# A change to a kernel

A Trainium2 kernel in Tile. Each change is traced through the code before it is run; then its result is given, and at the end why.

## The inputs

From the reference program:

~~~python
D_MODEL = 2048
BATCH = 1
SEQ = 128
DEPTH = 2
DEC_BATCH = 1
DEC_SEQ = 256
PAST_LEN = 128
GRID_W = 64
HEAD_DIM = 128
N_Q_HEADS = 8
N_KV_HEADS = 2
Q_PER_KV = N_Q_HEADS // N_KV_HEADS
ATT_WIDTH = N_Q_HEADS * HEAD_DIM
KV_WIDTH = N_KV_HEADS * HEAD_DIM
HG_HEADS = 8
HG_DK = 128
HG_DV = 128
HG_KW = HG_HEADS * HG_DK
HG_VW = HG_HEADS * HG_DV
IN_AB = ATT_WIDTH + 2 * KV_WIDTH + 3 * HG_KW + 2 * HG_VW
MIX_WIDTH = ATT_WIDTH + HG_VW
N_AB_LAYERS = (DEPTH + 1) // 2
N_C_LAYERS = DEPTH // 2
POOL_WINDOWS = (2, 4, 8, 16)
POOL_GROUP = D_MODEL // len(POOL_WINDOWS)
D_FF = 4 * D_MODEL
Q_BLOCK = 128
HG_CHUNK = 16
ROPE_THETA = 10000.0
ROPE_HALF = HEAD_DIM // 2
EPS = 1e-6
N_MOD = 6
kernel_name = "hybrid_diffusion_prefix_ctx_step"
_drawn_inputs = setup_inputs
def setup_inputs(seed: int = 0) -> dict:
    key = jax.random.key(seed)
    ks = jax.random.split(key, 24)
    f32 = jnp.float32
    nrm = lambda k, shape, s=1.0: jax.random.normal(k, shape, f32) * s
    return {
        "x_prompt": nrm(ks[0], (BATCH, SEQ, D_MODEL)),
        "x_sample": nrm(ks[1], (DEC_BATCH, DEC_SEQ, D_MODEL)),
        "cache_k": nrm(ks[2], (DEC_BATCH, N_AB_LAYERS, PAST_LEN, N_KV_HEADS, HEAD_DIM)),
        "cache_v": nrm(ks[3], (DEC_BATCH, N_AB_LAYERS, PAST_LEN, N_KV_HEADS, HEAD_DIM)),
        "state_hgrn_fwd": nrm(ks[4], (DEC_BATCH, N_AB_LAYERS, HG_HEADS, HG_DK, HG_DV), 0.5),
        "state_hgrn_bwd": nrm(ks[5], (DEC_BATCH, N_AB_LAYERS, HG_HEADS, HG_DK, HG_DV), 0.5),
        "c": nrm(ks[6], (DEC_BATCH, D_MODEL)),
        "c_ctx": nrm(ks[7], (D_MODEL,)),
        "w_ada": nrm(ks[8], (DEPTH, D_MODEL, N_MOD * D_MODEL), 0.5 * D_MODEL ** -0.5),
        "b_ada": nrm(ks[9], (DEPTH, N_MOD * D_MODEL), 0.01),
        "norm_mix": 1.0 + nrm(ks[10], (DEPTH, D_MODEL), 0.02),
        "norm_mlp": 1.0 + nrm(ks[11], (DEPTH, D_MODEL), 0.02),
        "w_in_ab": nrm(ks[12], (N_AB_LAYERS, D_MODEL, IN_AB), D_MODEL ** -0.5),
        "w_out_ab": nrm(ks[13], (N_AB_LAYERS, MIX_WIDTH, D_MODEL), MIX_WIDTH ** -0.5),
        "q_norm": 1.0 + nrm(ks[14], (N_AB_LAYERS, HEAD_DIM), 0.02),
        "k_norm": 1.0 + nrm(ks[15], (N_AB_LAYERS, HEAD_DIM), 0.02),
        "hg_norm": 1.0 + nrm(ks[16], (N_AB_LAYERS, HG_DV), 0.02),
        "lb_raw": nrm(ks[17], (2, DEPTH + 1, HG_KW), 0.5),
        "w_pool": nrm(ks[18], (N_C_LAYERS, len(POOL_WINDOWS), POOL_GROUP, POOL_GROUP), POOL_GROUP ** -0.5),
        "pool_scale": 1.0 + nrm(ks[19], (N_C_LAYERS, D_MODEL), 0.1),
        "w_mlp_in": nrm(ks[20], (DEPTH, D_MODEL, D_FF), D_MODEL ** -0.5),
        "w_mlp_out": nrm(ks[21], (DEPTH, D_FF, D_MODEL), D_FF ** -0.5),
        "final_norm": 1.0 + nrm(ks[22], (D_MODEL,), 0.02),
    }
def setup_inputs(seed=0):
    import zlib
    import numpy as np
    out = dict(_drawn_inputs(seed))
    spreads = {}
    factors = {'cache_k': 6.935,
     'cache_v': 5.714,
     'state_hgrn_fwd': 21.756,
     'state_hgrn_bwd': 21.61,
     'norm_mix': 2.977,
     'norm_mlp': 4.92,
     'q_norm': 8.0,
     'k_norm': 7.897,
     'hg_norm': 8.0,
     'final_norm': 8.057,
     'pool_scale': 7.8}
    for name, (base, spread) in spreads.items():
        noise = np.random.default_rng([zlib.crc32(name.encode()), seed]).standard_normal(out[name].shape)
        drawn = base * np.exp(spread * noise) if base else spread * noise
        out[name] = __import__('jax').numpy.asarray(drawn.astype(out[name].dtype))
    for name, factor in factors.items():
        out[name] = (out[name] * factor).astype(out[name].dtype)
    return out
~~~

## The kernel

This version passes the check below. Parts that the changes do not touch are left out, as marked.

~~~python
from contextlib import ExitStack
import numpy as np
import concourse.bass as bass
import concourse.tile as tile
from concourse import mybir
from concourse._compat import with_exitstack
F32 = mybir.dt.float32
F32R = mybir.dt.float32r
U8 = mybir.dt.uint8
AF = mybir.ActivationFunctionType
ALU = mybir.AluOpType
PSUM = bass.MemoryType.PSUM
DRAM = bass.MemoryType.DRAM
AX = mybir.AxisListType
P = 128
D = 2048
KC = D // P
T = 384
TP = 128
TS = 256
STREAMS = ((0, 0, TP), (1, TP, TS))
DFF = 8192
HEADS = 8
EPS = 1e-6
WINDOWS = (2, 4, 8, 16)
BAND = P + max(WINDOWS) // 2
ATT_SCALE = P ** -0.5
LEVELS = (1, 2, 4, 8, 16, 32, 64)
COL_Q, COL_K, COL_V = 0, 1024, 1280
COL_HQ, COL_ZF, COL_ZB, COL_HI, COL_HG = 1536, 2560, 3584, 4608, 5632
SH1, SC1, G1, SH2, SC2, G2 = range(6)
FIRST = (((0,) * 4, (1,) * 4), (1, 1, 1, 1, 0, 0, 0, 1), (0, 1, 1, 1, 0, 1, 0, 1), (0, 1, 1, 1, 0, 1, 0, 1))
SPLIT_RING = 5
AHEAD = 4
PSRD = 2.4
LEAD = 6
WARM = (4, 3, 7)
WARM_START = 8
HY1 = 4.0
HY = (3.1, 3.1, 2.5, 3.1)
ED = 2.0
# ... lines 42 to 47 stand in the diff
    ident = np.eye(P, dtype=f)
    t = np.arange(P)
    masks = np.zeros((P, 1 + len(LEVELS), P), f)
    masks[:, 0] = ident
    for n, b in enumerate(LEVELS):
        same = (t[:, None] // (2 * b)) == (t[None, :] // (2 * b))
        other = (t[:, None] // b) != (t[None, :] // b)
        masks[:, n + 1] = same & other
    half = 64
    inv = (f(10000.0) ** (-np.arange(0, half, 2, dtype=f) / f(half))).astype(f)
    tok = np.arange(TS)
    ar = (tok // 64).astype(f)[:, None] * inv
    ac = (tok % 64).astype(f)[:, None] * inv
    ang = np.concatenate([ar, ar, ac, ac], axis=-1).astype(f)
    rope = np.stack([np.cos(ang).T, np.sin(ang).T], axis=1).astype(f)
    rot = np.zeros((P, P), f)
    for m in range(P):
        if (m // 32) % 2 == 0:
            rot[m + 32, m] = -1.0
        else:
            rot[m - 32, m] = 1.0
    sel = np.zeros((P, 6 + 2 * HEADS - 1), f)
    for v in range(2):
        sel[v::32, v] = 1.0
    for j in range(4):
        sel[32 * j, 2 + j] = 1.0
    sel[:, 6 + HEADS - 1] = 1.0
    fold = np.zeros((P, 2, 32), f)
    for b in range(4):
        for v in range(2):
            for j in range(4):
                for n in range(4):
                    fold[b * 32 + v * 16 + j * 4 + n, 0, v * 16 + b * 4 + n] = 1.0
    for b in range(2):
        for v in range(2):
            for n in range(8):
                fold[b * 16 + v * 8 + n, 1, v * 16 + b * 8 + n] = 1.0
    pool = np.zeros((P, len(WINDOWS), T + BAND), f)
    for g, w in enumerate(WINDOWS):
        for off, length in ((0, TP), (TP, TS)):
            full = np.zeros((length, length), f)
            for j in range(length):
                lo = min(max(j - w // 2, 0), length)
                hi = min(max(j + w - w // 2, 0), length)
                full[lo:hi, j] = f(1.0) / f(hi - lo)
                full[j, j] -= f(1.0)
            if length == TP:
                pool[:, g, :TP] = full
            else:
                pool[:, g, TP:T] = full[:P]
                pool[:, g, T:] = full[P:, TS - BAND:]
    return {"mats": np.concatenate([ident, rot, fold.reshape(P, -1), sel], axis=1),
            "tables": np.concatenate([masks.reshape(P, -1), rope.reshape(P, -1)], axis=1), "band": pool}
def view(base, dims, extra=0):
    return bass.AP(tensor=base.tensor, offset=base.offset + extra,
                   ap=[list(base.ap[0])] + [list(d) for d in dims])
class Model:
    def __init__(self, ctx, tc, a):
        self.ctx, self.tc, self.nc, self.a = ctx, tc, tc.nc, a
# ... lines 107 to 112 stand in the diff
        self.items.append({"kind": "w", "src": src, "shape": shape, "proc": proc, "pre": pre})
    def a_unit(self, src, shape, proc):
        self.items.append({"kind": "a", "src": src, "shape": shape, "proc": proc, "pre": None, "half": {}})
    def load(self, n):
        if n >= len(self.items) or "raw" in self.items[n] or self.items[n]["kind"] == "r":
            return
        it = self.items[n]
        raw = it.get("pool", self.raw_pool).tile([P, 2048], F32, name="raw", tag="raw")
        k = it["shape"][0]
        dst = raw.rearrange("p (k c) -> p k c", k=k)
        eng = self.nc.gpsimd if it.get("queue") else self.nc.sync
        eng.dma_start(dst[:, :k // 2] if it.get("one") else dst, it["src"])
        it["raw"] = raw
    def split_hi(self, j):
        n, half = divmod(j, 2)
        if n >= len(self.items) or j <= self.done_split:
            return
        it = self.items[n]
        if it["kind"] == "w" and n < self.n_start and not (it.get("one") and half):
            if self.live == SPLIT_RING:
                return
            self.live += 1
        self.done_split = j
        if it["kind"] == "r":
            return
        self.load(n)
        if it.get("one") and half:
            return
        k, c = it["shape"]
        raw = it["raw"][:, half * 1024:(half + 1) * 1024]
        if it["kind"] == "a":
            it["half"][half] = raw.rearrange("p (k c) -> p k c", k=k // 2)
            if "pool" not in it:
                it["proc"](half, it["half"][half])
            return
        sp = self.split_pool.tile([P, 2, 1024], F32R, name="sp", tag="sp")
        self.nc.scalar.activation(sp[:, 0], raw, AF.Copy)
        self.lows.append((sp, raw))
        it.setdefault("sp", {})[half] = sp.rearrange("p s (k c) -> p s k c", k=k // 2)
    def split_lo(self):
        while self.lows:
            sp, raw = self.lows.pop(0)
            self.nc.vector.tensor_tensor(sp[:, 1], raw, sp[:, 0].bitcast(F32), op=ALU.subtract)
    def flush(self):
        while self.pend:
            self.pend.pop(0)()
    def task(self, queue, gen, delay=0.0):
        self.queues[queue].append([gen, self.now + delay])
    def later_on(self, fn):
# ... lines 162 to 164 left out
        self.task("e", gen(), ED)
    def advance(self, q):
# ... lines 167 to 169 left out
        except StopIteration:
            q.pop(0)
# ... lines 172 to 178 left out
    def drain(self, *names):
        for name in names:
            while self.queues[name]:
                self.advance(self.queues[name])
    def drain_bg(self):
        self.drain("e", "h", "q")
    def run(self):
        self.done_split = -1
        self.lows = []
        self.live = 0
        for n in (0, 1, 2, 4, 3, 5):
            self.load(n)
        last_a = max(n for n, it in enumerate(self.items) if "pool" in it) - 3
        real = [it["kind"] == "w" and not (it.get("one") and half) for it in self.items for half in range(2)]
        for j in range(2 * len(self.items)):
# ... lines 194 to 210 left out
            it = self.items[n]
            if it["kind"] == "r":
                if half == 0:
                    self.flush()
                    if it["pre"]:
                        it["pre"]()
                    self.split_lo()
                    self.tick(0.0)
                    it["proc"](0, it["of"]["sp"][0])
                    self.live -= 1
                continue
            if it["kind"] == "a" or (it.get("one") and half):
                self.split_lo()
                if "pool" in it:
                    self.flush()
                    it["proc"](half, it["half"][half])
                continue
            if half == 0 and it["pre"]:
                self.flush()
                it["pre"]()
# ... lines 231 to 233 left out
            it["proc"](half, it["sp"][half])
            self.live -= n < self.n_start and not it.get("again")
# ... lines 236 to 246 left out
    def job(self, w, r0, c0, nk, mov, evac, pre=None, tail=False):
        st = {}
        nc = self.nc
        def make(u):
            def proc(half, sp):
                if u == 0 and half == 0:
                    st["ps"] = [self.acc.tile([P, 512], F32, name="acc", tag="acc") for _ in range(2)]
                g0 = u * 8 + half * 4
                if tail and u == nk - 1 and half == 1:
# ... lines 256 to 264 left out
                    self.pend.append(lambda: evac(st["ps"], (1,)))
# ... lines 266 to 268 left out
                if u == nk - 1 and half == 1:
                    self.pend.append(lambda: evac(st["ps"]))
# ... lines 271 to 280 left out
    def acc_pair(self):
        return [self.acc.tile([P, 512], F32, name="acc", tag="acc") for _ in range(2)]
    def start_units(self, w, specs, pre=None):
        tiles = {}
        def make(q, n):
            def proc(half, sp):
# ... lines 287 to 289 left out
                if q == 3:
                    self.pend.append(lambda: specs[n][1](tiles[n]))
            return proc
        return [self.quarter(w, specs[n][0], q, make(q, n), pre) for q in range(4) for n in range(len(specs))]
    def first_units(self, w, specs):
        tiles = {}
# ... lines 296 to 306 left out
        def make(s, n):
            def proc(half, sp):
                if n < 4:
                    tiles[n] = self.acc_pair()
                elif s == 0:
                    tiles[n] = [self.ps_s.tile([P, 512], F32, name="acc", tag="s"),
                                self.ps_bg.tile([P, 512], F32, name="acc", tag="bg")]
# ... lines 314 to 316 left out
                if n < 4:
                    self.pend.append(lambda: put_aside(s, n))
                elif s == last:
                    self.pend.append(lambda: specs[n][1](tiles[n]))
# ... lines 321 to 329 left out
        for s in range(last):
            units[5 * s]["pre"] = lambda: self.drain("f")
        units[5 * last]["pre"] = self.open_mix
        return units
    def job_tok(self, w, c0, evac):
        st = {}
        nc = self.nc
        def make(u):
            def proc(half, sp):
                if u == 0 and half == 0:
                    st["ps"] = [self.acc.tile([P, 512], F32, name="acc", tag="acc") for _ in range(3)]
# ... lines 341 to 352 left out
                if u == 1 and half == 1:
                    self.pend.append(lambda: evac(st["ps"]))
            return proc
        for u in range(2):
            src = w[u * 1024:(u + 1) * 1024, c0:c0 + 256].rearrange("(k p) c -> p k c", p=P)
            self.w_unit(src, (8, 256), make(u))
    def h_mov(self, kc):
        return self.hh[:, kc], self.hl[:, kc]
    def part(self, layer, which):
        return self.mods[:, layer * 6 + which]
    def ada_done(self, layer, which, chunk0, n, ps):
        nc = self.nc
        dst = self.part(layer, which)[:, chunk0:chunk0 + n]
        b = self.b_t[:, layer * 96 + which * 16 + chunk0:layer * 96 + which * 16 + chunk0 + n]
        nc.vector.tensor_tensor(dst, ps, b.unsqueeze(2).to_broadcast([P, n, 2]), op=ALU.add)
        if which in (SC1, SC2):
            g0 = (0 if which == SC1 else 32) + layer * 16 + chunk0
            g = self.gain_t[:, g0:g0 + n].unsqueeze(2).to_broadcast([P, n, 2])
            nc.vector.scalar_tensor_tensor(dst, dst, 1.0, g, op0=ALU.add, op1=ALU.mult)
        if which == G1 and layer == 1:
            g = self.gain_t[:, 80 + chunk0:80 + chunk0 + n].unsqueeze(2).to_broadcast([P, n, 2])
            nc.vector.tensor_tensor(dst, dst, g, op=ALU.mult)
    def ada_pe(self, layer, which, block, each=None, then=None):
        nc = self.nc
        st = {}
        c0 = which * D + block * 512
        def make(u):
            def proc(half, raw):
                if u == 0 and half == 0:
                    st["ps"] = self.ps_a.tile([P, 512], F32, name="psa", tag="a")
                for k in range(2):
                    kc = u * 4 + half * 2 + k
                    j = kc % 4
                    nc.tensor.matmul(st["ps"][32 * j:32 * j + 32], self.cpad[:, kc], raw[:, k],
                                     start=(u == 0), stop=(u == 3))
                if each:
                    each(2 * u + half)
                if layer == 0 and which in (SH1, SC1):
                    self.tick(0.5)
                if u == 3 and half == 1:
                    if layer == 0 and which in (SH1, SC1):
                        self.drain("f")
                    rows = self.small.tile([P, 512], F32, name="adarow", tag="adarow")
                    nc.scalar.activation(rows, st["ps"], AF.Copy)
                    if layer == 0 and which in (SH1, SC1):
                        self.task("f", finish(rows), PSRD)
                        if block == 0:
# ... lines 400 to 411 stand in the diff
            for i in range(4):
                nc.tensor.matmul(ps[:, i], rows[:, i * P:(i + 1) * P], self.sel[:, 0:2], start=True, stop=True)
            self.ada_done(layer, which, block * 4, 4, ps)
            if then:
                then()
            yield 0.0
        for u in range(4):
            src = self.a["w_ada"][layer, u * 512:(u + 1) * 512, c0:c0 + 512].rearrange("(k p) c -> p k c", p=P)
            self.a_unit(src, (4, 512), make(u))
            if layer == 0 and which in (SH1, SC1):
                self.items[-1]["pool"] = self.ada_pool
    def ada_first(self, which, part, each, then=None):
        nc = self.nc
        st = {}
        c0 = which * D + part * 256
        def make(u):
            def proc(half, raw):
                if u == 0 and half == 0:
                    st["ps"] = self.ps_a.tile([P, 512], F32, name="psa", tag="a")
                for k in range(4):
                    kc = u * 8 + half * 4 + k
                    nc.tensor.matmul(st["ps"][32 * k:32 * k + 32, :256], self.cpad[:, kc], raw[:, k],
                                     start=(kc < 4), stop=(kc >= 12))
                each(2 * u + half)
                self.tick(0.5)
                if u == 1 and half == 1:
                    self.drain("f")
                    rows = self.small.tile([P, 512], F32, name="adarow", tag="adarow")
                    nc.scalar.activation(rows[:, :256], st["ps"][:, :256], AF.Copy)
                    self.task("f", finish(rows), PSRD)
                    if part == 0:
                        self.drain("f")
            return proc
        def finish(rows):
            ps = self.ps_bg.tile([P, 2, 2], F32, name="psr", tag="bg")
            for i in range(2):
                nc.tensor.matmul(ps[:, i], rows[:, i * P:(i + 1) * P], self.sel[:, 0:2], start=True, stop=True)
            self.ada_done(0, which, part * 2, 2, ps)
            if then:
                if part == 0:
                    self.keep_busy(WARM_START)
                then()
            yield 0.0
        for u in range(2):
            src = self.a["w_ada"][0, u * 1024:(u + 1) * 1024, c0:c0 + 256].rearrange("(k p) c -> p k c", p=P)
            self.a_unit(src, (8, 256), make(u))
            self.items[-1]["pool"] = self.ada_pool
    def ada_fold(self, layer, which, n, k, folded):
        ps = self.ps_bg.tile([P, 32], F32, name="psr", tag="bg")
        self.nc.tensor.matmul(ps, folded[:k], self.fold[:k, n], start=True, stop=True)
        self.ada_done(layer, which, 0, KC, ps.rearrange("p (v k) -> p k v", v=2))
        yield 0.0
    def ada_dve(self, layer, which, block):
        nc = self.nc
        st = {}
        c0 = which * D + block * 1024
        def make(u):
# ... lines 469 to 475 stand in the diff
                        nc.vector.tensor_scalar(st["acc"][:, v], raw[:, 0], s, None, op0=ALU.mult)
                    else:
                        nc.vector.scalar_tensor_tensor(st["acc"][:, v], raw[:, 0], s, st["acc"][:, v],
                                                       op0=ALU.mult, op1=ALU.add)
                if kc == KC - 1:
                    self.task("f", finish(), 4.0)
# ... lines 482 to 490 stand in the diff
                    nc.tensor.matmul(psr[32 * j:32 * j + 32], self.ones[:, :32],
                                     st["acc"][:, v, cb * 512:(cb + 1) * 512], start=True, stop=True)
            rows = self.small.tile([P, 512], F32, name="adarow", tag="adarow")
            nc.scalar.activation(rows, psr, AF.Copy)
            at = block * 16
            nc.gpsimd.dma_start(folded[at:at + 16], rows[0::32].rearrange("j (n c) -> j n c", n=4))
            yield 6.0
            if block == 1:
                yield from self.ada_fold(layer, which, 1, 32, folded)
        for u in range(8):
            src = self.a["w_ada"][layer, u * 256:(u + 1) * 256, c0:c0 + 1024].rearrange("(k p) c -> p k c", p=P)
            self.a_unit(src, (2, 1024), make(u))
    def setup(self):
        nc, tc, ctx, a = self.nc, self.tc, self.ctx, self.a
        pool = lambda name, **k: ctx.enter_context(tc.tile_pool(name=name, **k))
        cp = self.cp = pool("const", bufs=1)
        self.small = pool("small", bufs=1)
        self.raw_pool = pool("rawp", bufs=RAW_RING)
        self.split_pool = pool("splitp", bufs=SPLIT_RING)
        self.hpool = pool("hp", bufs=1)
        self.acc = pool("acc", bufs=4, space=PSUM)
        self.ps_bg = pool("psbg", bufs=2, space=PSUM)
        self.ps_s = pool("pss", bufs=1, space=PSUM)
        self.ps_a = pool("psa", bufs=1, space=PSUM)
        dram = pool("spill", bufs=1, space=DRAM)
        self.x_spill = dram.tile([P, 3, D], F32, name="x_spill")
        self.x_kept = [dram.tile([P, KC, T], F32, name="x_kept") for _ in range(2)]
        self.early = ctx.enter_context(ExitStack())
        self.O = self.early.enter_context(tc.tile_pool(name="early", bufs=1, side="right")).tile(
            [P, HEADS, T], F32, name="O")
        self.start_ctx = ExitStack()
        sp = self.start_ctx.enter_context(tc.tile_pool(name="start", bufs=1, side="right"))
        self.tmp = sp
        self.ada_pool = self.start_ctx.enter_context(tc.tile_pool(name="adap", bufs=4, side="right"))
        mats = cp.tile([P, 2 * P + 64 + 6 + 2 * HEADS - 1], F32, name="mats")
        nc.sync.dma_start(mats, a["mats"])
        self.ident, self.rot, self.sel = mats[:, :P], mats[:, P:2 * P], mats[:, 2 * P + 64:]
        self.fold = mats[:, 2 * P:2 * P + 64].rearrange("p (n m) -> p n m", n=2)
        self.ones = cp.tile([P, P], F32, name="ones")
        nc.gpsimd.memset(self.ones, 1.0)
        self.eps = cp.tile([P, 1], F32, name="eps")
        nc.gpsimd.memset(self.eps, EPS)
# ... lines 533 to 548 left out
        def turn(out, t):
            n = out.shape[1]
            ps = self.ps_bg.tile([P, P], F32, name="pvec", tag="bg")
            nc.tensor.transpose(ps[:, :n], t, self.ident[:n, :n])
            nc.vector.tensor_copy(out, ps[:, :n])
        line = lambda x: x.rearrange("(n p) -> n p", p=P)
# ... lines 555 to 603 left out
    def spread_x(self):
        ps = self.ps_bg.tile([P, T], F32, name="pbc", tag="bg")
        self.spread(ps, self.ss)
# ... lines 607 to 621 left out
    def turn_x(self, kc):
        nc = self.nc
        x = self.xt[:, :, kc * P:(kc + 1) * P]
        ps = self.ps_bg.tile([P, 3, P], F32, name="px", tag="bg")
# ... lines 626 to 642 left out
    def make_h(self, *args):
        for _ in self.making(*args):
            pass
    def making(self, chunks, xn, sh, sc, act=False):
        nc = self.nc
        prev = None
        for n, kc in enumerate(list(chunks) + [None]):
# ... lines 650 to 675 left out
    def square_into(self, kcs, late=False):
        nc = self.nc
        add = self.nc.vector.tensor_tensor
        for kc in kcs:
            sq = self.sqp.tile([P, T], F32, name="sq", tag="sq", bufs=3)
            nc.scalar.activation(sq, self.x[:, kc], AF.Square)
            self.sqs.append(sq)
        if kcs[0] < 2 and len(self.sqs) == 2:
            self.sqacc = self.sqp.tile([P, T], F32, name="sqacc", tag="sqacc", bufs=1)
            add(self.sqacc, self.sqs.pop(0), self.sqs.pop(0), op=ALU.add)
        while kcs[0] > 1 and len(self.sqs) > (late or kcs[-1] == KC - 1):
            add(self.sqacc, self.sqacc, self.sqs.pop(0), op=ALU.add)
    def norm(self):
# ... lines 689 to 691 left out
        for b in range(3):
            for n, t in enumerate([self.sqacc] + self.sqs):
# ... lines 694 to 701 left out
        self.spread(pb, r)
        self.keep_busy(WARM[2])
        return pb
    def keep_busy(self, n):
        if n:
            ps = self.ps_bg.tile([P, P], F32, name="busy", tag="bg")
            for _ in range(n):
                self.nc.tensor.matmul(ps, self.ident, self.ident, start=True, stop=True)
    def spread(self, out, r):
        for b in range(3):
            self.nc.tensor.matmul(out[:, b * P:(b + 1) * P], r[:, b:b + 1].to_broadcast([P, P]), self.ident,
                                  start=True, stop=True)
# ... lines 714 to 719 left out
    def norm_h(self, layer, sh, sc):
        xn = self.normed(self.norm())
        self.new_h()
        self.task("h", self.keep_x(layer), 4.0)
        making = self.making(range(KC), xn, self.part(layer, sh), self.part(layer, sc), 1)
        for n in (6, 3, 3, 2, 2, 1):
            for _ in range(n):
# ... lines 727 to 733 left out
    def hgrn_jobs(self, pair, between=None):
        nc = self.nc
        w = self.a["w_in_ab"][0]
        st = {}
        def evac_z(d):
            def go(ps):
                if d == 0:
                    st["f"] = [self.hg.tile([P, 2, T], F32, name="f", tag="f", bufs=3) for _ in range(2)]
                sig = [self.sig() for _ in range(2)]
# ... lines 743 to 751 left out
        def evac_q(ps):
            st["q"] = [self.hg.tile([P, T], F32, name="hq", tag="hq", bufs=2) for _ in range(2)]
            sig = [self.sig() for _ in range(2)]
# ... lines 755 to 760 left out
        def evac_i(ps):
            self.drain("e", "h")
# ... lines 763 to 768 left out
            for o in range(2):
                self.task("h", self.hgrn_head(2 * pair + o, o, st), 1.5)
            self.task("h", self.hgrn_norm(pair))
        c = pair * 256
        specs = [(COL_ZF + c, evac_z(0)), (COL_ZB + c, evac_z(1)), (COL_HQ + c, evac_q)]
        if pair == 0:
            first = self.first_units(w, specs + [(COL_Q + 256 * p, self.q_evac(p)) for p in range(2)])
            for part in range(2):
                keep, self.items = self.items, []
                for which in (SC1, SH1):
                    each = lambda i, part=part, o=4 * (which == SH1): self.first_work(part, i + o)
                    self.ada_first(which, part, each, (lambda part=part: self.first_h(2 * part, 2 * part + 2))
                                   if which == SH1 else None)
                now, self.items = self.items, keep
                for it, n in zip(now, FIRST[0][part]):
                    self.items += first[:n]
                    del first[:n]
                    self.items.append(it)
            self.items.append(first.pop(0))
            for b in range(1, 4):
                keep, self.items = self.items, []
                for which in (SC1, SH1):
                    each = lambda i, b=b, o=8 * (which == SH1): self.start_work(b, i + o)
                    self.ada_pe(0, which, b, each, (lambda b=b: self.first_h(4 * b, 4 * b + 4))
                                if which == SH1 else None)
                now, self.items = self.items, keep
                for it, n in zip(now, FIRST[b]):
                    self.items.append(it)
# ... lines 797 to 805 left out
    def hgrn_head(self, h, o, st):
# ... lines 807 to 814 left out
        for d, at in ((0, 0), (1, 3)):
            nc.vector.tensor_scalar(A[:, at * T:(at + 1) * T], f[:, d], -1.0, 1.0, op0=ALU.mult, op1=ALU.add)
# ... lines 817 to 828 left out
        ps = self.ps_bg.tile([P, 3, P], F32, name="pl", tag="bg")
# ... lines 830 to 833 left out
        for n, b in enumerate(LEVELS):
            pl = self.ps_bg.tile([P, 3, P], F32, name="pl", tag="bg")
# ... lines 836 to 838 left out
            for at, par in ((0, 1), (2 * T + b, 0)):
                x = view(base, [[2 * b, T // b], [1, b]], at)
# ... lines 841 to 850 left out
        ps = self.ps_bg.tile([P, 4, P], F32, name="pl", tag="bg")
# ... lines 852 to 860 left out
        po = self.ps_bg.tile([P, 3, P], F32, name="po", tag="bg")
# ... lines 862 to 869 left out
        pt = self.ps_bg.tile([P, 2, P], F32, name="pst", tag="bg")
# ... lines 871 to 880 left out
    def hgrn_norm(self, pair):
# ... lines 882 to 885 left out
        for h in (2 * pair, 2 * pair + 1):
# ... lines 887 to 889 left out
            pb = self.ps_bg.tile([P, T], F32, name="pbh", tag="bg")
# ... lines 891 to 893 left out
    def gate_jobs(self, pair):
        nc = self.nc
        def evac(ps):
            sig = [self.sig() for _ in range(2)]
# ... lines 898 to 911 left out
    def q_evac(self, p):
        nc = self.nc
        def go(ps):
            sq = [self.hg.tile([P, T], F32, name="qsq", tag="qsq", bufs=2) for _ in range(2)]
# ... lines 916 to 918 left out
            self.task("q", rest(sq), QD)
        def rest(sq):
            pr = self.ps_bg.tile([P, 2, 3, 2], F32, name="pqs", tag="bg")
# ... lines 922 to 931 left out
    def qk_evac(self, dst, gain, new_k=False):
        nc = self.nc
        def go(ps):
            for o in range(2):
                nc.scalar.activation(dst[:, o], ps[o][:, :T], AF.Copy)
            self.task("q", norm())
        def norm():
            pr = self.ps_bg.tile([P, 512], F32, name="pqs", tag="bg")
# ... lines 940 to 949 left out
            for o in range(2):
                pb = self.ps_bg.tile([P, T], F32, name="pbh", tag="bg")
# ... lines 952 to 955 left out
            if new_k:
                pk = self.ps_bg.tile([P, 2, P], F32, name="pk", tag="bg")
# ... lines 958 to 965 left out
    def rope_into(self, dst):
        nc = self.nc
        for o in range(2):
            s = dst[:, o, TP:]
            pr = self.ps_bg.tile([P, TS], F32, name="prt", tag="bg")
# ... lines 971 to 976 left out
    def att_jobs(self):
        nc, a = self.nc, self.a
        w = a["w_in_ab"][0]
        def evac_v(ps):
# ... lines 981 to 984 left out
            ps = self.ps_bg.tile([P, 2, P], F32, name="pck", tag="bg")
# ... lines 986 to 1002 left out
    def scores(self, h):
# ... lines 1004 to 1007 left out
        s1 = self.ps_bg.tile([P, 512], F32, name="s1", tag="bg")
        s2 = self.ps_bg.tile([P, 512], F32, name="s2", tag="bg")
# ... lines 1010 to 1017 left out
        for n, (s, _) in enumerate(parts):
            nc.vector.tensor_reduce(mx[:, n:n + 1], s, axis=AX.X, op=ALU.max)
        nc.vector.scalar_tensor_tensor(mx, mx, -1.0, rs, op0=ALU.mult, op1=ALU.mult)
        for n, (s, e) in enumerate(parts):
            nc.scalar.activation(e, s, AF.Exp, bias=mx[:, n:n + 1], scale=rs[:, n:n + 1], accum_out=sm[:, n:n + 1])
        nc.vector.reciprocal(sm, sm)
        for n, (_, e) in enumerate(parts):
            nc.vector.tensor_scalar(e, e, sm[:, n:n + 1], None, op0=ALU.mult)
        return p
    def turned(self, p):
        nc, wk = self.nc, self.attp
        t1 = self.ps_s.tile([P, 2, 2, P], F32, name="t1", tag="s")
        t2 = self.ps_bg.tile([P, 3, P], F32, name="t2", tag="bg")
        for a in range(2):
            for b in range(2):
                nc.tensor.transpose(t1[:, b, a], p[:, a, b * P:(b + 1) * P], self.ident)
            nc.tensor.transpose(t2[:, a], p[:, a, 2 * P:T], self.ident)
        nc.tensor.transpose(t2[:, 2], p[:, 0, T:], self.ident)
        pt = wk.tile([P, 7, P], F32, name="probt", tag="probt", bufs=1)
        nc.scalar.activation(pt[:, 0:4], t1.rearrange("p a b c -> p (a b) c"), AF.Copy)
        nc.vector.tensor_copy(pt[:, 4:7], t2)
        return pt
    def values(self, h, pt):
        nc, g = self.nc, h // 4
        v = self.V[:, :, g * P:(g + 1) * P]
        po = self.ps_s.tile([P, T], F32, name="pov", tag="s")
        nc.tensor.matmul(po[:, :P], v[:, 0], pt[:, 6], start=True, stop=True)
        for b, kb in enumerate((1, 2, 3)):
            nc.tensor.matmul(po[:, P:], v[:, kb], pt[:, 2 * b:2 * b + 2].rearrange("p a c -> p (a c)"),
                             start=(b == 0), stop=(b == 2))
        nc.scalar.activation(self.mixB[:, 0, h], po, AF.Copy)
        nc.vector.tensor_tensor(self.mixB[:, 1, h], po, self.mixB[:, 0, h].bitcast(F32), op=ALU.subtract)
    def sig(self):
        return self.mixp.tile([P, T], F32, name="sig", tag="sig", bufs=2)
    def open_mix(self):
        self.drain("f")
        self.start_ctx.close()
        self.mix_ctx = ExitStack()
        self.mixp = self.mix_ctx.enter_context(self.tc.tile_pool(name="mixp", bufs=1, side="right"))
        self.sig()
        self.rq = self.mixp.tile([P, HEADS, 3], F32, name="rq")
        self.oss = self.mixp.tile([P, HEADS, 3], F32, name="oss")
        self.ck = self.mixp.tile([P, 2, P], F32, name="ckt")
        self.V = self.mixp.tile([P, 4, 256], F32, name="V")
        self.K = self.mixp.tile([P, 2, 512], F32, name="K")
# ... lines 1063 to 1068 stand in the diff
        mf = self.hg.tile([P, 4 * T], F32, name="maskf", tag="arr")[:, :n * P]
        self.nc.gpsimd.dma_start(self.rope, self.a["tables"][:, n * P:].rearrange("p (n t) -> p n t", n=2))
        self.nc.gpsimd.dma_start(mf, self.a["tables"][:, :n * P])
        self.nc.gpsimd.tensor_copy(self.masks, mf.rearrange("p (n t) -> p n t", n=n))
    def open_x(self):
        self.drain_bg()
        self.hg_ctx.close()
        self.xctx = self.ctx.enter_context(ExitStack())
        xp = self.xctx.enter_context(self.tc.tile_pool(name="xp", bufs=1))
        self.x = xp.tile([P, KC, T], F32, name="x")
        self.sqp = xp
        self.task("q", self.read_x(), 1.0)
    def read_x(self):
        for k in range(0, KC, 4):
            for b in range(3):
                self.nc.gpsimd.dma_start(self.x[:, k:k + 4, b * P:(b + 1) * P],
                                         self.x_spill[:, b, k * P:(k + 4) * P].rearrange("p (k t) -> p k t", t=P))
            yield 3.8
    def after_in(self):
        self.drain_bg()
        self.mixA = self.hpool.tile([P, 2, HEADS, T], F32R, name="mixA", tag="hh")
        self.mixB = self.hpool.tile([P, 2, HEADS, T], F32R, name="mixB", tag="hl")
        for h in range(HEADS):
            self.split_act(self.mixA[:, 0, h], self.mixA[:, 1, h], self.O[:, h])
            if h == 2:
                gate = self.last_gate()
            if h == 3:
                gate()
        self.attp = self.mix_ctx.enter_context(self.tc.tile_pool(name="attp", bufs=1, side="right"))
        self.task("q", self.attend())
    def mix_mov(self, m):
        return lambda kc: (getattr(self, m)[:, 0, kc], getattr(self, m)[:, 1, kc])
    def out_jobs(self):
        w = self.a["w_out_ab"][0]
        for half, m in ((1, "mixA"), (0, "mixB")):
            for p in range(8):
                def evac(ps, os=(0, 1), p=p, half=half):
                    for o in os:
                        self.add_x(2 * p + o, ps[o], self.part(0, G1))
                    if half == 0:
                        self.square_into([2 * p + o for o in os])
                at = len(self.items)
                self.job(w, half * 1024, p * 256, 1, self.mix_mov(m), evac,
                         self.drain_bg if p == half == 0 else None, half == 0 and p == 7)
                if p == 0 and half:
                    self.items[at]["early"] = self.after_in
    def keep_x(self, layer):
        for k in range(0, KC, 4):
            self.nc.gpsimd.dma_start(self.x_kept[layer][:, k:k + 4], self.x[:, k:k + 4])
            yield 4.0
    def settle(self, layer):
        nc = self.nc
        old = {}
        for kc in range(-2, KC):
            if kc + 2 < KC:
                t = old[kc + 2] = self.mlpp.tile([P, T], F32, name="xold", tag="xold", bufs=3)
                nc.gpsimd.dma_start(t, self.x_kept[layer][:, kc + 2])
            if kc >= 0:
                g, t = self.part(layer, G2), old.pop(kc)
# ... lines 1128 to 1132 left out
    def open_mlp(self):
        self.mlp_ctx = ExitStack()
        self.mlpp = self.mlp_ctx.enter_context(self.tc.tile_pool(name="mlpp", bufs=1))
        self.tmp = self.mlpp
    def mlp_jobs(self, layer, first, ada=()):
        nc = self.nc
        w1, w2 = self.a["w_mlp_in"][layer], self.a["w_mlp_out"][layer]
# ... lines 1140 to 1142 left out
        def next_ada():
            if ada:
                ada.pop(0)()
        for ch in range(last + 1):
            for p in range(4):
                def evac1(ps, p=p):
                    if p == 0:
                        self.hid = self.mlpp.tile([P, 2, 8, T], F32R, name="hid", tag="hid")
                    r = [self.mlpp.tile([P, T], F32, name="relu", tag="relu", bufs=2) for _ in range(2)]
                    q = [self.mlpp.tile([P, T], F32, name="rsq", tag="rsq", bufs=2) for _ in range(2)]
# ... lines 1153 to 1157 left out
                pre = (lambda: self.task("h", self.settle(layer), 4.0)) if (ch, p) == (last, 0) else None
                c0 = ch * 1024 + p * 256
                if ch == 0 and p < 2:
                    two.append((c0, evac1))
# ... lines 1162 to 1167 left out
            for p in range(8):
                def evac2(ps, os=(0, 1), p=p, ch=ch):
                    if ch in (0, last) and p == 0:
                        self.drain("h")
                    for o in os:
# ... lines 1173 to 1177 left out
                        else:
                            self.add_x(kc, ps[o], self.part(layer, G2))
                        if ch == last and layer == 1:
                            self.task("f", self.final_chunk(kc), 1.0)
                    if ch == last and layer == 0:
# ... lines 1183 to 1189 left out
    def pool_jobs(self):
# ... lines 1191 to 1193 left out
        for g in range(4):
            st = {}
            def proc(half, sp, g=g, st=st):
                if half == 0:
                    more = [self.acc] * 3 if g % 2 == 0 else [self.acc, self.ps_a, self.ps_s]
                    tags = ["acc"] * 3 if g % 2 == 0 else ["acc", "a", "s"]
                    st["ps"] = [m.tile([P, 512], F32, name="acc", tag=t) for m, t in zip(more, tags)]
# ... lines 1201 to 1211 left out
                if half == 1:
                    y = self.poolp.tile([P, 3, 512], F32, name="ytok", tag="ytok", bufs=2)
                    for t, ps in enumerate(st["ps"]):
                        nc.scalar.activation(y[:, t], ps, AF.Copy)
                    ys.append(y)
# ... lines 1217 to 1221 left out
    def make_more(self, n):
        for _ in range(n):
            next(self.pool_h, None)
    def pool_pre(self):
        self.drain("f")
        self.mlp_ctx.close()
        self.pool_ctx = ExitStack()
        self.poolp = self.pool_ctx.enter_context(self.tc.tile_pool(name="poolp", bufs=1))
# ... lines 1230 to 1243 left out
    def pool_band(self, g, y):
        nc = self.nc
        for c in range(4):
            po = self.ps_bg.tile([P, T], F32, name="pp", tag="bg")
# ... lines 1248 to 1252 left out
            self.add_x(kc, po, self.part(1, G1))
            self.square_into([kc], True)
    def final_chunk(self, kc):
        nc = self.nc
        if kc == 0:
# ... lines 1258 to 1260 left out
            self.fss = self.mlpp.tile([P, 3, KC], F32, name="fss")
        ps = self.ps_bg.tile([P, 3, P], F32, name="pf", tag="bg")
# ... lines 1263 to 1266 left out
        junk = self.mlpp.tile([P, P], F32, name="fjunk", tag="fjunk", bufs=2)
# ... lines 1268 to 1270 left out
    def finish(self):
        nc, a = self.nc, self.a
        r = self.mlpp.tile([P, 3], F32, name="frstd")
# ... lines 1274 to 1285 left out
    def build(self):
        ctx, tc, a = self.ctx, self.tc, self.a
# ... lines 1288 to 1290 left out
        def to_mlp0():
            self.mix_ctx.close()
            self.early.close()
            self.open_mlp()
            yield from self.norm_h(0, SH2, SC2)
        def to_mlp1():
            self.drain("f")
            self.pool_ctx.close()
            self.open_mlp()
            yield from self.norm_h(1, SH2, SC2)
        self.hgrn_jobs(0)
        n0 = len(self.items)
        value, key, *queries = self.att_jobs()
        self.hgrn_jobs(1, key)
        self.hgrn_jobs(2, queries[0])
        self.hgrn_jobs(3)
        queries[1]()
        value()
        for p in range(4):
            self.gate_jobs(p)
        n1 = len(self.items)
        self.out_jobs()
        n2 = len(self.items)
        def units(go, *args):
            keep, self.items = self.items, []
            go(*args)
            made, self.items = self.items, keep
            return made
        def dve(*parts):
            return [u for layer, which in parts for b in range(2) for u in units(self.ada_dve, layer, which, b)]
        def pe(*parts):
            return [u for which in parts for b in range(4) for u in units(self.ada_pe, 0, which, b)]
        def spread(body, extra, lo, hi):
            out, done = [], 0
            for n, it in enumerate(body):
                want = min(max(n - lo, 0) * len(extra) // (hi - lo), len(extra))
                out += extra[done:want]
                done = max(done, want)
                out.append(it)
            return out + extra[done:]
        mix, self.items = self.items, []
        self.mlp_jobs(0, to_mlp0)
        mlp0, self.items = self.items, []
        self.pool_jobs()
# ... lines 1335 to 1341 stand in the diff
        self.n_start = n0
        self.run()
        self.drain("f")
        self.finish()
        self.mlp_ctx.close()
@with_exitstack
def hybrid_step_kernel(ctx: ExitStack, tc: tile.TileContext, a):
    ctx.enter_context(tc.manual_schedule())
    Model(ctx, tc, a).build()
_INS = ["x_prompt", "x_sample", "cache_k", "cache_v", "state_hgrn_fwd", "state_hgrn_bwd", "c", "c_ctx", "w_ada",
        "b_ada", "norm_mix", "norm_mlp", "w_in_ab", "w_out_ab", "q_norm", "k_norm", "hg_norm", "lb_raw", "w_pool",
        "pool_scale", "w_mlp_in", "w_mlp_out", "final_norm"]
_OUTS = [("out_yp", (1, 128, 2048)), ("out_ys", (1, 256, 2048)), ("out_k", (1, 1, 128, 2, 128)),
         ("out_v", (1, 1, 128, 2, 128)), ("out_sf", (1, 1, 8, 128, 128)), ("out_sb", (1, 1, 8, 128, 128))]
# ... lines 1356 to 1362 stand in the diff
    for n, v in given.items():
        arrays[f"in_{n}"] = v
        a[n] = nc.dram_tensor(f"in_{n}", v.shape, mybir.dt.from_np(v.dtype), kind="ExternalInput").ap()
    for n, shape in _OUTS:
        a[n] = nc.dram_tensor(n, shape, F32, kind="ExternalOutput").ap()
    a["out_s"] = (a["out_sf"], a["out_sb"])
    with tile.TileContext(nc) as tc:
        hybrid_step_kernel(tc, a)
    r = _run(nc, [arrays], core_ids=[0])
    return tuple(r.results[0][n] for n, _ in _OUTS)
~~~

## The check

Each version is built for the chip and then run in the instruction-level simulator with its race detector on. The run must end, and the outputs must be finite and agree with the reference within bounds. A version can fail by a data race, a semaphore race, a deadlock, NaN or inf, wrong values, a read of memory that it has not written, or a refusal by the build. The simulator fills memory that was never written with NaN and refuses most reads of bytes that still belong to an earlier tile. Tile gives a tile its slot at its first write; tiles of one tag take their slots in the order in which the code first writes them, while other ready work may be reordered; a deadlock over slots is found when the kernel is built.

## Change 1, to the kernel above

~~~diff
--- before.py
+++ after.py
@@ -42,6 +42,7 @@
 QD = 2.5
 SPILL = 10
 RAW_RING = 3
+QUIET = (0, 9, 10, 20, 20, 28, 36, 37, 38, 38, 39, 49, 50, 51, 52, 53)
 DMA_AHEAD = 6
 def _const_arrays():
     f = np.float32
@@ -107,6 +108,7 @@
         self.items = []
         self.pend = []
         self.sqs = []
+        self.folded = {}
         self.queues = {"e": [], "h": [], "q": [], "f": []}
         self.now = 0.0
     def w_unit(self, src, shape, proc, pre=None):
@@ -400,12 +402,13 @@
                             self.drain("f")
                     else:
                         if block == 0:
-                            self.folded = self.small.tile([P, P], F32, name="folded", tag="folded", bufs=2)
+                            self.folded[layer, which] = self.small.tile([P, P], F32, name="folded", tag="folded", bufs=3)
+                        folded = self.folded[layer, which]
                         for v in range(2):
                             at = block * 32 + v * 16
-                            nc.gpsimd.dma_start(self.folded[at:at + 16], rows[v::32].rearrange("j (n c) -> j n c", n=4))
+                            nc.gpsimd.dma_start(folded[at:at + 16], rows[v::32].rearrange("j (n c) -> j n c", n=4))
                         if block == 3:
-                            self.task("f", self.ada_fold(layer, which, 0, P, self.folded), 6.5)
+                            self.task("f", self.ada_fold(layer, which, 0, P, folded), 6.5)
             return proc
         def finish(rows):
             ps = self.ps_bg.tile([P, 4, 2], F32, name="psr", tag="bg")
@@ -469,7 +472,8 @@
             def proc(half, raw):
                 kc = u * 2 + half
                 if kc == 0:
-                    st["acc"] = self.mlpp.tile([P, 2, 1024], F32, name="adaacc", tag="adaacc")
+                    self.drain("f")
+                    st["acc"] = self.accp.tile([P, 2, 1024], F32, name="adaacc", tag="adaacc")
                 for v in range(2):
                     s = self.cpad[:, kc, v:v + 1]
                     if kc == 0:
@@ -482,9 +486,9 @@
             return proc
         def finish():
             if block == 0:
-                self.folded = self.small.tile([P, P], F32, name="folded", tag="folded", bufs=2)
-            folded = self.folded
-            psr = self.ps_a.tile([P, 512], F32, name="psa", tag="a")
+                self.folded[layer, which] = self.small.tile([P, P], F32, name="folded", tag="folded", bufs=3)
+            folded = self.folded[layer, which]
+            psr = self.ps_bg.tile([P, 512], F32, name="psa", tag="bg")
             for v in range(2):
                 for cb in range(2):
                     j = 2 * v + cb
@@ -1063,6 +1067,7 @@
         self.Q = self.mixp.tile([P, HEADS, T], F32, name="Q")
         self.nc.gpsimd.dma_start(self.ck, self.a["cache_k"][0, 0])
         self.nc.gpsimd.dma_start(self.V[:, 3], self.a["cache_v"][0, 0].rearrange("t h d -> t (h d)"))
+        self.accp = self.ctx.enter_context(self.tc.tile_pool(name="accp", bufs=1))
         self.hg_ctx = ExitStack()
         self.hg = self.hg_ctx.enter_context(self.tc.tile_pool(name="hgp", bufs=1))
         n = 1 + len(LEVELS)
@@ -1335,7 +1340,18 @@
         pool, self.items = self.items, []
         self.mlp_jobs(1, to_mlp1)
         mlp1 = self.items
-        self.items = mix[:n0] + spread(mix[n0:], pe(G1, SH2, SC2), 0, len(mix) - n0 - 3)
+        body, quiet = mix[n0:], dve((0, SH2))
+        steps = len(body) - 3
+        own = pe(G1, SC2)
+        out, done = [], 0
+        for n, it in enumerate(body):
+            want = min(n * len(own) // steps, len(own))
+            out += own[done:want]
+            done = want
+            out.append(it)
+            for _ in range(QUIET.count(n)):
+                out.append(quiet.pop(0))
+        self.items = mix[:n0] + out + own[done:] + quiet
         self.items += spread(mlp0, dve((0, G2), *[(1, which) for which in range(5)]), 9, len(mlp0) - 26)
         self.items += pool
         self.items += spread(mlp1, dve((1, G2)), 9, len(mlp1) - 40)
@@ -1356,7 +1372,7 @@
 def kernel(**inputs):
     import concourse.bacc as _bacc
     from concourse.bass_utils import run_bass_kernel_spmd as _run
-    nc = _bacc.Bacc("TRN2", target_bir_lowering=False, num_devices=1)
+    nc = _bacc.Bacc("TRN2", target_bir_lowering=False, num_devices=1, dynamic_dma_scratch_size=8192)
     arrays, a = {}, {}
     given = {n: np.ascontiguousarray(inputs[n]) for n in _INS}
     given.update(_const_arrays())
~~~

### Trace

1. The diff in order.
   - `QUIET`: 16 step numbers.
   - `self.folded = {}`: an attribute becomes a dict.
   - `ada_pe`: the folded tile is keyed by `(layer, which)`, and tag "folded" goes from 2 to 3 slots.
   - `ada_dve` start: `self.drain("f")` is added, and "adaacc" moves from `mlpp` to `accp`.
   - `ada_dve` finish: the dict is used, and `psr` moves from `ps_a`/"a" to `ps_bg`/"bg".
   - `open_mix`: new pool `accp`, bufs=1, left side, on `self.ctx`.
   - `build`: SH2 of layer 0 moves from `pe` to `dve`, placed by `QUIET`.
   - `kernel`: `dynamic_dma_scratch_size=8192`.

2. `QUIET` and its pops. `dve((0, SH2))` makes 2 blocks of 8 units, 16 items. `QUIET` also has 16 entries, so `quiet.pop(0)` cannot run dry. Body length: three HGRN pairs with four jobs of two units give 24, key, value and two query jobs give 8, four gate jobs give 8, and `out_jobs` gives 16. That is 56, so `steps` is 53, and the last entry, 53, lies inside. Some of those functions are partly left out, but the trailing `+ own[done:] + quiet` catches any remainder.

3. Order of the interleave. `own` holds G1 (items 0 to 15) and SC2 (16 to 31), with `want = n*32//53`. At n=0 there is no own item, then body[0], then quiet unit 0. At n=27 `want` is 16, so G1 is complete. At n=34 it is 20, so SC2 block 0 is complete. At n=53 it is 32. SH2 block 0 takes entries 0, 9, 10, 20, 20, 28, 36, 37, and block 1 takes 38, 38, 39, 49 to 53. Is G1 ready for `add_x(..., self.part(0, G1))`? `out_jobs` begins near step 40, while the G1 fold is queued near 27 with delay 6.5. The margin is about 13 steps.

4. Does `accp` exist before the first `ada_dve` proc? That proc runs inside `split_hi`, ahead of the item's turn. `units[5 * last]["pre"] = self.open_mix` precedes at least the last five start units, and the first quiet unit is item n0+1. `AHEAD = 4` suggests a look-ahead of a couple of items; the loop lines are left out. The attribute is made in time on what is printed.

5. Pool nesting. `accp` is entered on `self.ctx` just before `hg_ctx` on the left side. `hg_ctx.close()` in `open_x` then removes the pool above it, and `xp`, `mlpp` and `poolp` stack on top later. `mix_ctx`, `early` and `start_ctx` are on the right side. No printed left pool opened before `accp` closes while it lives.

6. Space. `accp` takes 2*1024*4 = 8192 bytes and folded gains 512. The scratch gives back 8192. During the mix and pool phases the net growth is 512 bytes, and in the MLP phases `mlpp` loses 8192. The total cannot be formed because `hgp` and other tiles are left out.

7. Is the smaller descriptor scratch enough? The skill's hang guide names too many descriptors for the Pool carveout as a hang cause. The larger printed Pool-queue loads are `read_x` (128 partitions by 4 runs, 512 runs) and a raw load with 4 runs per partition (512 runs, 32 per engine). Taking 16 partitions of 8 KiB per ring and 16 bytes per descriptor, a ring holds 8192, or 512 per engine. 32 fits.

8. Accumulator life. Block 0's `finish` reads `st["acc"]` on TensorE. Block 1's first op writes a new tile in the sole slot. Could `finish` be emitted after that write, so that the slot waits on a reader behind it? `self.drain("f")` runs before the `accp.tile` call, and `drain` loops until the queue is empty, so the reads precede. kc=0 writes both v planes with `tensor_scalar`, and kc=1 to 15 accumulate, so no byte of acc is read unwritten. The two DVE passes read fp32 SBUF raw and a `[P,1]` scalar, which is legal. Consecutive accumulations onto acc are a same-engine read-after-write, and the tracked dependencies order it.

9. Could that drain emit something at a wrong point? The "f" queue in the mix holds folds and dve finishes. Neither touches the `ps_a` block being accumulated by `ada_pe`. In the last MLP the "f" queue gets `final_chunk` only at ch == last, and `spread(mlp1, dve((1, G2)), 9, len(mlp1) - 40)` ends well before. Draining early adds PE waits on the DMA into folded.

10. `psr` in "bg". With SH2 finishing while an `ada_pe` block is open, the single `ps_a` slot would be held across four units; moving to `ps_bg` avoids that. [P,512] fp32 is exactly one 2 KiB bank. Four matmuls write partitions 0, 32, 64, 96 with `start=True`; each clears only its own quadrant, per the Trainium skill's page on PSUM, so none damages another. The tile is written and copied by ScalarE before the `yield`. PSUM banks stay at 4+2+1+1 = 8.

11. Can "bg" now deadlock? A cycle needs both "bg" slots to be held by tiles whose readers are emitted later. The "f" queue already takes "bg" in the mix through `ada_fold`. In `scores`, both s1 and s2 are consumed by the `Exp` activations before `return p` in the printed lines. The attend body is left out. No holding across a yield is printed, though the new consumer is ScalarE rather than VectorE.

12. `rows`, tag "adarow", one slot: `ada_pe` writes it and issues its DMAs in one proc call, and `finish` does so before its yield. Each later write waits for the earlier DMAs. No interleave splits them.

13. Folded tiles. First writes come in the order G1 (step 7 or so), SC2 (34), SH2 (after 37). At most three can be live, and there are 3 slots. Without keys, SC2 and SH2 would have shared a name; now block 1 of SH2 and blocks 1 to 3 of SC2 look up their own tile. Rows 0 to 31 of SH2 get 16 per block, and `ada_fold(..., 1, 32, folded)` reads only `[:32]`. SC2 fills 4*32 = 128 rows. No unwritten byte is read. In mlp0 the parts run one after another, each drained by the next block's start.

14. Is SH2 in `mods` before `norm_h(0, SH2, SC2)` reads it? `to_mlp0` has no printed `drain("f")`. The last quiet unit follows body[53], and its proc runs ahead in `split_hi`. Then come `finish` after 4.0 and the fold after 6.0 more. Body[54] and [55], four halves, plus the look-ahead remain. At the `HY` values near 3, if they are ticks per half, that is 12 and more against about 10. The SC2 fold with delay 6.5 had a similar place already. The tick lines are left out, so this margin is plausible but not closed by a printed line.

15. Raw ring. An extra dve unit reads its raw in `split_hi`, on VectorE, possibly ahead of pending `split_lo` subtractions. A cycle needs its load to wait on a slot whose subtraction is still in `lows`, three loads back. `split_lo` runs on every "a" turn and on the first half of every "r" item; the call before a w item's `proc` is left out.

16. Weighing: no printed line yields a fault. The riskiest new access is the SH2 part read by `norm_h`, resting on task timing (step 14); then the 512 bytes of space and "bg" order. The accumulator reuse is closed by `self.drain("f")`. The forecast is a pass, with a premature SH2 read as the main alternative.

Verdict before the run: it passes the check (chance of passing: 77 in 100).

### Result

The version passed the check. It also gave the right result on a Trainium2 chip.

## Why change 1 passed

A near version deadlocked:

~~~text
DeadlockException: Deadlock detected!
Tile adaacc_5222 (needed by I-5223, InstTensorScalarPtr from kernel.py::479) is waiting for a slot of tag 'adaacc' (without tag= or offset=, a tile's tag is its name) of pool 'accp' (bufs=1); all of that tag's slots are held by adaacc_1561.
Tile raw_5340 (needed by I-5341, InstDMACopy from kernel.py::126) is waiting for a slot of tag 'raw' (without tag= or offset=, a tile's tag is its name) of pool 'rawp' (bufs=3); all of that tag's slots are held by raw_5132, raw_5216, raw_5338.
If the tiles on a line above must be live at the same time, raise bufs= for their tag or give some of them another tag.
  line 1384, in kernel: with tile.TileContext(nc) as tc:
~~~

From that version to this one:

~~~diff
--- before.py
+++ after.py
@@ -43,5 +43,5 @@
 SPILL = 10
 RAW_RING = 3
-QUIET = (0, 9, 10, 20, 20, 28, 36, 37, 37, 38, 38, 49, 50, 51, 52, 53)
+QUIET = (0, 9, 10, 20, 20, 28, 36, 37, 38, 38, 39, 49, 50, 51, 52, 53)
 DMA_AHEAD = 6
 def _const_arrays():
@@ -473,4 +473,5 @@
                 kc = u * 2 + half
                 if kc == 0:
+                    self.drain("f")
                     st["acc"] = self.accp.tile([P, 2, 1024], F32, name="adaacc", tag="adaacc")
                 for v in range(2):
~~~

The tightest place is the single "adaacc" slot of `accp`. Block 0's `finish` matmuls read `st["acc"]`, but `self.task("f", finish(), 4.0)` emits them later. If block 1's first `tensor_scalar` is emitted before them, it needs a slot whose last readers come later in the code. `self.drain("f")` before `self.accp.tile(...)` emits `finish` first, whatever the delay.

The near version lacked that line. Its `QUIET` also put block 0's last unit and block 1's first in the same step (the pair `37, 37`). Its message has adaacc_5222 waiting for the slot held by adaacc_1561, and raw_5340 waiting with all three "raw" slots held. Likely I-5223 stops VectorE. The `split_lo` subtractions and raw reads behind it then never run, so raw slots stay held, and TensorE work ahead of `finish` likely waits on VectorE work behind it.

The rule comes from the message and the code: with bufs=1 and the engines held to code order by `tc.manual_schedule()`, the old tile's readers should be issued before the new tile's first write, or they can end up waiting on work behind it. The earlier kernel also had one "adaacc" slot and no drain; likely the wide `spread` of units let the 4.0 delay run out there. The drain with the old `QUIET`, or the new `QUIET` without the drain, is not run.

The trace in hindsight. The forecast was right. Step 8 decided it: it asked whether `finish` could be emitted after the next block's write and closed that with `self.drain("f")`.

Loose number in step 14: "12 and more against about 10". Four halves at the printed `HY` values, if those are the ticks, give 10.0 to 12.4, and 11.8 for one of each. The look-ahead that step 14 adds rests on `AHEAD = 4` and on loop lines that are left out, so the margin is unproven.

Step 16 ranked the SH2 read first, while the near run broke at the accumulator.

Steps 4, 11, 14 and 15 rested partly on left-out lines, step 6 on an unformed total. The pass settles those doubts for this schedule: space, "bg" order, raw ring, SH2 timing. The correct chip result agrees on the values.

To carry over. When, under `tc.manual_schedule()`, delayed generators read a tile from a bufs=1 tag and the work is re-interleaved, check that every reader of the old tile is emitted before the next tile's first write, for example by an explicit drain, since a tick delay alone does not guarantee it.
